# A change to a kernel

A Trainium2 kernel in raw Bass. Each change is traced through the code before it is run; then its result is given, and at the end why.

## The inputs

From the reference program:

~~~python
D_MODEL = 1024
BATCH = 1
SEQ = 1024
DEPTH = 2
N_META = 16
HEAD_DIM = 128
HA = 4
HB = 4
DA = HA * HEAD_DIM
DB = HB * HEAD_DIM
CONV_WIDTH = 4
CHUNK = 64
Q_BLOCK = 128
W_IN_COLS = 4 * DA + 2 * HA + 3 * DB
SSM_WIDTH = D_MODEL
GROUP = 16
N_GROUPS = SSM_WIDTH // GROUP
STATE = 64
D_FF = int(math.ceil(8 * D_MODEL / 3 / 256)) * 256
N_EVEN = (DEPTH + 1) // 2
N_ODD = DEPTH // 2
EPS = 1e-6
kernel_name = "hybrid_deltanet_stickbreak_s5_trunk"
~~~

The reference program's inputs, by name, type and shape:

~~~text
x: float32 [1, 1024, 1024]
meta_tokens: float32 [16, 1024]
norm_mix_pre: float32 [2, 1024]
norm_mix_post: float32 [2, 1024]
norm_ffn_pre: float32 [2, 1024]
norm_ffn_post: float32 [2, 1024]
ffn_w_gate: float32 [2, 1024, 2816]
ffn_w_up: float32 [2, 1024, 2816]
ffn_w_down: float32 [2, 2816, 1024]
hyb_w_in: float32 [1, 1024, 3592]
hyb_conv_w: float32 [1, 4, 1536]
dn_a_log: float32 [1, 4]
dn_dt_bias: float32 [1, 4]
dn_out_norm: float32 [1, 128]
hyb_w_out: float32 [1, 1024, 1024]
ssm_w_in: float32 [1, 1024, 1024]
ssm_lambda_re: float32 [1, 64, 64]
ssm_lambda_im: float32 [1, 64, 64]
ssm_log_step: float32 [1, 64]
ssm_b_re: float32 [1, 64, 64, 16]
ssm_b_im: float32 [1, 64, 64, 16]
ssm_c_re: float32 [1, 64, 16, 64]
ssm_c_im: float32 [1, 64, 16, 64]
ssm_d: float32 [1, 1024]
ssm_w_glu: float32 [1, 1024, 2048]
~~~

## The kernel

This version passes the check below. Parts that the changes do not touch are left out, as marked.

~~~python
from contextlib import ExitStack
import numpy as np
import concourse.bass as bass
from concourse import mybir
F32 = mybir.dt.float32
F32R = mybir.dt.float32r
I32 = mybir.dt.int32
ALU = mybir.AluOpType
ACT = mybir.ActivationFunctionType
P = 128
N_META, SEQ, D = 16, 1024, 1024
T = N_META + SEQ
KT = D // P
# ... lines 14 to 18 left out
CUTS = [(0, 352), (352, 344), (696, 344)]
# ... lines 20 to 29 left out
G_CH, STATE, CH = 16, 64, 8
# ... lines 31 to 37 left out
SLOTS = 6
# ... lines 39 to 85 left out
def cuts_of(r):
    return CUTS if r < 3 else LATE_CUTS
# ... lines 88 to 234 left out
def slots_of(name):
    return next((n, s) for phase, n, s in STREAM if phase == name)
def trunk(nc, xT, wstream, small_in, const_in, s5_in, outT):
    with ExitStack() as ctx:
# ... lines 239 to 249 left out
        x_hi = sb("x_hi", [P, KT, T], F32R)
        x_lo = sb("x_lo", [P, KT, T], F32R)
# ... lines 252 to 261 left out
        w_hi = sb("w_hi", [P, SLOTS, 1024], F32R)
        w_lo = sb("w_lo", [P, SLOTS, 1024], F32R)
# ... lines 264 to 277 left out
        psum = ctx.enter_context(nc.psum_tensor("psum", [P, 8, 512], F32))
        bank = [psum[:, i, :] for i in range(8)]
# ... lines 280 to 287 left out
        half_rows = [slice(0, HB), slice(HB, P)]
# ... lines 289 to 298 left out
        x_ready = sem("x_ready")
        group_done = sem("group_done")
# ... lines 301 to 303 left out
        nm_square = sem("nm_square")
        nm_log = sem("nm_log")
        nm_root = sem("nm_root")
        nm_resid = sem("nm_resid")
        nm_normed = sem("nm_normed")
        nm_high = sem("nm_high")
# ... lines 310 to 320 left out
        dn = {k: sem("dn_" + k) for k in (
# ... lines 322 to 324 left out
            "ks", "rhs", "vn", "vn_sb", "o", "kdv", "state", "o_scale", "o_norm", "o_t", "o_gated", "o_hi", "out")}
# ... lines 326 to 353 left out
        DOWN_BANKS = 3
        def glu_bank(t, v):
# ... lines 356 to 363 stand in the diff
            if r == 3:
                return glu_mul, 3 + 15 + 3 * (c + 1)
            return down_free, DOWN_BANKS + 24 * (PAIRS * r // 2 - 1) + 8 * c + 4 * (half + 1)
# ... lines 367 to 370 left out
        dve_chain_sem = sem("dve_chain")
        def last_reader(name, i, slot):
            if name.startswith("ffn"):
                turn = int(name[3:]) * PAIRS + i
                return (gu_done, turn * 6 + slot // 2 + 5) if slot < 4 else (down_done, turn * 24 + 25)
            if name == "gates":
                return group_done, GATE_GROUPS + 2
            if name == "ssm_in":
                return group_done, GROUPS_BEFORE[name] + (3 * slot + 15 if i else 8 + slot + 1)
            if name == "w_out_b" or (name == "glu_b" and i == 1):
                return group_done, GROUPS_BEFORE[name] + i * 18 + 12 + slot + 1
            at = GROUPS_BEFORE[name] + i * 12
            return group_done, at + (6 * (slot // 2) + 6 if name[:3] == "glu" else 3 * slot + 3)
        def split_value(name, i, j):
            return first_slab(name) + i * len(slots_of(name)[1]) + j + 3
        block = ctx.enter_context(nc.Block())
        @block.sync
        def _(sp):
            z = s5_views(carve)
            def load_win(m):
                s = m % 2
                sp.dma_start(z["a"][s][:, A_WIN:A_PH], s5_set[m][:, A_WIN:A_PH]).then_inc(s5[f"win_loaded{s}"], 16)
            def load_phases(m):
                s = m % 2
                sp.dma_start(z["a"][s][:, A_PH:N_SET_A], s5_set[m][:, A_PH:N_SET_A]).then_inc(s5[f"a_loaded{s}"], 16)
            def load_out_weights(m, s):
                sp.dma_start(z["b"][s], s5_set[m][:, N_SET_A:N_SET_ALL]).then_inc(s5[f"b_loaded{s}"], 16)
            def load_u(m):
                if m >= U_BUFS:
                    sp.wait_ge(s5["y"], m - U_BUFS + 1)
                if m < 4:
                    sp.wait_ge(u_stored[m], 16 * 4)
                else:
                    for h in range(3 * (m - 4), 3 * (m - 4) + 3):
                        sp.wait_ge(u_moved[h % 3], 16 * (h // 3 + 1))
                sp.dma_start(s5_u_in[m % U_BUFS].rearrange("p g j -> p (g j)"),
                             s5_u[m].rearrange("t (c g) j -> (t c) (g j)", g=GPT)).then_inc(s5[f"u_loaded{m % U_BUFS}"], 16)
            def load_y(m):
                sp.wait_ge(s5["y_stored"], 16 * (m + 2))
                sp.wait_ge(s5["gelu"], m + 1)
                sp.dma_start(z["yh"].rearrange("p (r j) -> p r j", r=CH),
                             s5_y[m].rearrange("(r c) (g j) -> (c g) r j", r=CH, g=GPT)
                             ).then_inc(s5["y_loaded"], 16)
            def copy_toeplitz(m):
                sp.wait_ge(s5["k_stored"], (m + 2) * (16 * CH))
                for t in range(CH):
                    sp.dma_start(s5_set[m][t * G_CH:t * G_CH + G_CH, A_TOEPLITZ:N_SET_ALL].rearrange("c (g w) -> c g w", g=GPT),
# ... lines 418 to 423 left out
            def s5_tile(m):
                s = m % 2
                if m + 2 < KT:
                    sp.wait_ge(s5["v"], m + 1)
                    load_win(m + 2)
                    sp.wait_ge(s5["x"], m + 1)
# ... lines 430 to 434 left out
                if m + 2 < KT:
                    sp.wait_ge(s5["y"], m + 1)
                    load_out_weights(m + 2, s)
            sp.dma_start(const[:, 0:2 * P], const_in[:, 0:2 * P]).then_inc(params_loaded, 16)
            sp.dma_start(small[:], small_in).then_inc(params_loaded, 16)
            for c in (1, 2):
                a, n = CUTS[c]
                sp.dma_start(first_h[c][:, :, 0:n], xT[:, :, a:a + n]).then_inc(first_loaded[c], 16)
            for at, end in ((C_INCL, C_LEVEL), (C_SEL, N_CONST_USED)):
                sp.dma_start(const[:, at:end], const_in[:, at:end]).then_inc(zeros_written, 16)
            masks = lambda x: x.rearrange("p (l c) -> p l c", c=P)
            for half, r in enumerate(half_rows):
                cols = slice(HB * half, HB * half + HB)
                at, end = C_LEVEL, C_LEVEL + P * (LEVELS - 1)
                sp.dma_start(masks(const[r, at:end])[:, :, 0:HB], masks(const_in[r, at:end])[:, :, cols]
                             ).then_inc(zeros_written, 16)
                sp.dma_start(const[r, end:end + HB], const_in[r, C_ID:C_ID + P][:, cols]).then_inc(zeros_written, 16)
            def by_channel(name, slab):
                return slab.rearrange("(g c) w -> c g w", g=GPT) if name[0:3] == "glu" else slab
            for name, count, slots in STREAM:
                base = first_slab(name)
                def load(i, name=name, slots=slots, base=base, js=range(SLOTS)):
                    for j, slot in list(enumerate(slots))[js.start:js.stop]:
                        n = base + i * len(slots) + j
                        sp.wait_ge(split_done, n + 1)
                        sp.dma_start(stage[:, slot % 2, :], by_channel(name, wstream[n])
                                     ).then_inc(stage_loaded[slot % 2], 16)
                if name == "ssm_in":
# ... lines 463 to 469 stand in the diff
                    load(1, js=range(2, 4))
                    s5_first_loads(1)
                    load_u(2)
                    load_u(3)
                elif name == "glu_a":
# ... lines 475 to 480 left out
                elif count == 1:
                    load(0)
                elif count == 2:
                    load(0)
                    load(1)
                elif name == "ffn0":
                    with sp.Fori(0, TOEPLITZ_LAG) as i:
                        load(i)
                    sp.wait_ge(zeros_written, 16 * 11)
                    with sp.Fori(TOEPLITZ_LAG, count) as i:
                        load(i)
                        copy_toeplitz(i - TOEPLITZ_LAG)
                else:
                    with sp.Fori(0, count) as i:
                        load(i)
        @block.gpsimd
        def _(pool):
# ... lines 498 to 500 left out
            def split(name, slots, i, before):
                for j, slot in enumerate(slots):
                    h = slot % 2
                    same = [s for s in slots if s % 2 == h]
                    use = stream_uses(name, lambda s: s % 2 == h) + i * len(same) + same.index(slot)
                    n = first_slab(name) + i * len(slots) + j
                    pool.wait_ge(stage_loaded[h], (use + 1) * 16)
                    if before is not None:
                        pool.wait_ge(*last_reader(before, i - 1, slot))
                    elif slot in last_of:
                        pool.wait_ge(*last_reader(*last_of[slot], slot))
# ... lines 512 to 518 left out
                    pool.tensor_tensor(per_block(w_hi[:, slot, :]), src, ones_block, ALU.mult).then_inc(high_split, 1)
                    pool.wait_ge(high_split, n + 1)
                    pool.tensor_tensor(per_block(w_lo[:, slot, :]), src, per_block(w_hi[:, slot, :]).bitcast(F32),
# ... lines 522 to 535 left out
            for name, count, slots in STREAM:
# ... lines 537 to 541 left out
                elif count > 2:
                    with pool.Fori(1, count) as i:
                        split(name, slots, i, name)
                for slot in slots:
                    last_of[slot] = (name, count - 1)
        @block.tensor
        def _(pe):
            mm = pe.matmul
            def gemm(out, slot, k, xk, cut, first, last, hi=x_hi, lo=x_lo):
                a, n = cut
                wk = slice(k * P, k * P + P)
                mm(out[:, 0:n], w_hi[:, slot, wk], hi[:, xk, a:a + n], start=first, stop=False)
                mm(out[:, 0:n], w_hi[:, slot, wk], lo[:, xk, a:a + n], start=False, stop=False)
                return mm(out[:, 0:n], w_lo[:, slot, wk], hi[:, xk, a:a + n], start=False, stop=last)
            def tile_groups(name, i, group0, js=None):
                _, slots = slots_of(name)
                for j, slot in list(enumerate(slots))[js or slice(None)]:
                    pe.wait_ge(split_done, split_value(name, i, j))
                    for c, cut in enumerate(CUTS):
                        g = group0 + (i * len(slots) + j) * len(CUTS) + c
                        pe.wait_ge(group_free, g + 1)
# ... lines 563 to 574 stand in the diff
                    pe.wait_ge(split_done, split_value(name, i, j))
                    pe.wait_ge(group_free, group0 + len(slots) * c + j + 1)
                    for k in range(KT):
                        last = gemm(bank[j], slots[j], k, k, CUTS[c], k == 0, k == KT - 1)
                    last.then_inc(group_done, 1)
            def glu_groups(name, i, item, pair, c, parts=(0, 1)):
                _, slots = slots_of(name)
                for v in parts:
# ... lines 583 to 585 left out
                    for k in range(KT):
                        last = gemm(glu_bank(item, v), slots[2 * pair + v], k, k, LATE_CUTS[c], k == 0, k == KT - 1)
                    last.then_inc(group_done, 1)
            def norm_sum(r, c, m):
                n = cuts_of(r)[c][1]
                e = norm_event(r, c, m)
# ... lines 592 to 604 stand in the diff
                    last = mm(sums[:, 0:n], ones, sq[k // 4][:, k % 4, 0:n], start=(k == 0), stop=(k == KT - 1))
                last.then_inc(nm_sum, 1)
            zb = s5_build_views(carve, A1)
            def build_turn(m, part):
                if part == 0:
                    pe.wait_ge(s5["m"], m + 1)
                pe.wait_ge(s5["win"], 2 * m + part + 1)
                for q in range(QP):
                    last = pe.transpose(bank[7][:, q * P:q * P + P], zb["m"][part][:, q, :], ident)
                last.then_inc(s5["win_t"], 1)
            def build_k(m):
                pe.wait_ge(s5["win"], 2 * m + 3)
                for q in range(QP):
                    o = bank[7][:, q * 2 * G_CH:(q + 1) * 2 * G_CH]
                    mm(o, zb["m"][0][:, q, :], zb["cc"][0][:, q, :, :], start=True, stop=False)
                    last = mm(o, zb["m"][1][:, q, :], zb["cc"][1][:, q, :, :], start=False, stop=True)
                last.then_inc(s5["k"], 1)
# ... lines 622 to 632 stand in the diff
                def down(i, c):
                    pe.wait_ge(split_done, split_value(name, i, 5))
                    pe.wait_ge(act_ready, (base + i) * 6 + 2 * c + 2)
                    for m in range(KT):
                        pe.wait_ge(down_free, (base + i) * 24 + c * 8 + m + 1)
                        b = bank[4 + (8 * c + m) % DOWN_BANKS]
                        slot = 4 + m // 4
                        for kk in range(2):
                            last = gemm(b, slot, kk * 4 + m % 4, kk, cuts_of(r)[c], kk == 0, kk == 1, act_hi, act_lo)
                        last.then_inc(down_done, 1)
                def pair(i):
                    for c in range(3):
# ... lines 645 to 660 stand in the diff
                with pe.Fori(1, end - 1) as i:
                    for c in range(3):
                        hidden(i, c, 0)
                        if layer == 0 and c == 1:
                            build_turn(i - 1, 0)
                        hidden(i, c, 1)
# ... lines 667 to 675 left out
                hidden(end, 0, 0)
                hidden(end, 0, 1)
                down(end - 1, 2)
                hidden(end, 1, 0)
                down(end, 0)
                hidden(end, 1, 1)
                norm_sum(r + 1, 0, 0)
                hidden(end, 2, 0)
# ... lines 684 to 686 left out
                hidden(end, 2, 1)
# ... lines 688 to 701 left out
            tile_groups("in_proj", 0, GATE_GROUPS, slice(1, 4))
# ... lines 703 to 710 left out
            def in_proj_steps(first, count):
                for at in range(first, first + count):
                    group, k = divmod(at, KT)
                    tile, c = divmod(group, len(CUTS))
# ... lines 715 to 721 left out
                    last = gemm(out, j, k, k, CUTS[c], k == 0, k == KT - 1)
                    if k == KT - 1:
                        last.then_inc(group_done, 1)
# ... lines 725 to 728 left out
            def heads(f):
                for h in range(HEADS):
                    last = f(h, slice(h * P, h * P + P))
                return last
            def dn_sum_k(n):
# ... lines 734 to 736 left out
                mm(b_x, ones, v["rk"], start=True, stop=True).then_inc(dn["sums"], 1)
            def dn_sum_q(n):
                pe.wait_ge(dn["squares"], 2 * n + 2)
                pe.wait_ge(dn["kd"], n + 1)
                mm(b_x, ones, v["rq"], start=True, stop=True).then_inc(dn["sums"], 1)
            def dn_bcast_g(n):
                if n:
                    pe.wait_ge(dn["qk"], n)
                heads(lambda h, hs: mm(b_y[:, hs], const[0:64, C_SEL + h * P:C_SEL + h * P + P], rows[0:64, n * P:n * P + P],
                                       start=True, stop=True)).then_inc(dn["bcast_g"], 1)
            def dn_bcast_b(n):
                if n:
                    pe.wait_ge(dn["vt"], n)
                heads(lambda h, hs: mm(b_z[:, hs], const[0:64, C_SEL + (4 + h) * P:C_SEL + (5 + h) * P],
                                       rows[0:64, n * P:n * P + P], start=True, stop=True)).then_inc(dn["bcast_b"], 1)
            def dn_kk(n):
                w = v[n % 2]
                pe.wait_ge(dn["kq"], n + 1)
                heads(lambda h, hs: mm(b_x[:, hs], w["k"][:, hs], w["kb"][:, hs], start=True, stop=True)
# ... lines 756 to 764 left out
            def dn_qk(n):
# ... lines 766 to 769 left out
                heads(lambda h, hs: mm(b_y[:, hs], w["k"][:, hs], w["q"][:, hs], start=True, stop=True)
# ... lines 771 to 819 left out
            def dn_ks(n):
# ... lines 821 to 825 left out
                heads(lambda h, hs: mm(b_s0[:, hs], w["kb"][:, hs], v["state"][:, hs], start=True, stop=True)
                      ).then_inc(dn["ks"], 1)
            def dn_vn(n):
# ... lines 829 to 831 left out
                heads(lambda h, hs: mm(b_s1[:, hs], w["u"][:, hs], w["vt"][:, hs], start=True, stop=True)).then_inc(dn["vn"], 1)
# ... lines 833 to 844 left out
            def dn_kdv(n):
                w = v[n % 2]
                pe.wait_ge(dn["kds"], n + 1)
                heads(lambda h, hs: mm(b_s1[:, hs], w["kds"][:, hs], w["t2"][:, hs], start=True, stop=True)
# ... lines 849 to 897 left out
            def sb_values(hd):
                pe.wait_ge(sk[f"loaded{hd % 2}"], 48 * (hd // 2 + 1))
                for n, j0 in enumerate(range(0, BLOCKS, 4)):
# ... lines 901 to 908 left out
            def sb_scores(g):
# ... lines 910 to 915 left out
                for a in range(0, nk, 512):
                    m = min(512, nk - a)
                    z = bank[2 * (i % 2) + a // 512]
                    last = mm(z[0:nq, 0:m], sv["q"][hd % 2][:, q0:q0 + nq], sv["k"][hd % 2][:, a:a + m],
                              start=True, stop=True)
                last.then_inc(sk["z"], 1)
            def sb_turn(g):
                _, nq, nk = query_block(g % BLOCKS)
                pe.wait_ge(sk["w"], g + 1)
                for n, j0 in enumerate(range(0, g % BLOCKS + 1, 4)):
# ... lines 926 to 932 left out
            def sb_out(g):
# ... lines 934 to 938 left out
                for j in range(i + 1):
                    w = min(P, nk - j * P)
                    last = mm(bank[6 + g % 2][:, 0:nq], sv["vt"][hd % 2][0:w, j * P:j * P + P],
# ... lines 942 to 965 left out
            def ssm_piece(i, c, tiles=range(4)):
                for j in tiles:
# ... lines 968 to 973 stand in the diff
            def ssm_late(hs):
                for h in hs:
# ... lines 976 to 978 left out
                    if h > 1:
                        pe.wait_ge(group_free, 6 + GROUPS_BEFORE["ssm_in"] + 12 + h - 1)
# ... lines 981 to 997 stand in the diff
                s, turn = m % 2, m // 2
                w = z["sets"][s]
# ... lines 1000 to 1002 left out
                for part in range(2):
                    for q in range(QP):
                        for b in range(2):
                            r = slice(STATE * b, STATE * b + STATE)
                            o = bank[q][r, part * NJ:part * NJ + NJ]
                            last = mm(o, w["win"][part][:, q, r], s5_u_in[m % U_BUFS][:, 2 * q + b, :], start=True, stop=True)
                last.then_inc(s5["v"], 1)
            def s5_outputs(m):
                s, turn = m % 2, m // 2
                w = z["sets"][s]
                half = [slice(STATE * b, STATE * b + STATE) for b in range(2)]
                pe.wait_ge(s5[f"b_loaded{s}"], (turn + 1) * 16)
                pe.wait_ge(s5["y_sb"], m + 1)
                js = slice(FIRST_Y, NJ)
                for q in range(QP):
                    o = [bank[4 + b][:, q * NY:q * NY + NY] for b in range(2)]
                    for b in range(2):
                        mm(o[b], w["t"][:, 2 * q + b, :], s5_u_in[m % U_BUFS][:, 2 * q + b, js], start=True, stop=False)
                    if q == 0:
                        pe.wait_ge(s5["x"], m + 1)
                    for b in range(2):
                        mm(o[b], w["wout"][0][half[b], q, :], z["x"][0][half[b], q, js], start=False, stop=False)
                    for b in range(2):
                        last = mm(o[b], w["wout"][1][half[b], q, :], z["x"][1][half[b], q, js], start=False, stop=True)
                last.then_inc(s5["y"], 1)
            def glu_steps(items, ks):
                for t in items:
                    for v in range(2):
                        j = 2 * (t // 3) + v
                        if ks.start == 0:
                            pe.wait_ge(split_done, split_value("glu_a", 0, j))
                        for k in ks:
                            pe.wait_ge(s5["lo"], k + 1)
                            last = gemm(glu_bank(t, v), slots_of("glu_a")[1][j], k, k, LATE_CUTS[t % 3], k == 0, k == KT - 1)
                        if ks.stop == KT:
                            last.then_inc(group_done, 1)
# ... lines 1039 to 1085 left out
        def _(act):
# ... lines 1087 to 1091 left out
            def norm_load(r, c):
                a, n = cuts_of(r)[c]
                if r == 4 and c == 2:
                    act.wait_ge(nm_stored[0], 16 * 7)
# ... lines 1096 to 1104 stand in the diff
                e = norm_event(r, c, m)
# ... lines 1106 to 1113 stand in the diff
                elif r:
                    act.wait_ge(nm_sum, e)
                for half in range(2):
# ... lines 1117 to 1122 stand in the diff
                e = norm_event(r, c, m)
                rs = sums_of(r, c)[:, 0:n]
                nc.scalar.preload_act_table_set("natural_log_exp_and_others")
                act.wait_ge(nm_sum, e + 1)
                A(rs, rs, ACT.Ln, scale=1.0 / D, bias=eps_col).then_inc(nm_log, 1)
                act.wait_ge(nm_log, e + 1)
                A(rs, rs, ACT.Exp, scale=-0.5).then_inc(nm_root, 1)
# ... lines 1130 to 1144 stand in the diff
                act.sem_inc(group_free, 1)
            for i in range(2):
# ... lines 1147 to 1154 left out
            norm_high(0, 0)
            norm_high(0, 1)
# ... lines 1157 to 1168 stand in the diff
                act.wait_ge(group_done, (1, 2, 5)[c])
                at = FRONT + a
# ... lines 1171 to 1174 left out
            tokens = slice(FRONT, T_ROWS)
# ... lines 1176 to 1183 left out
            def conv_tiles(i):
                for s in range(4):
# ... lines 1186 to 1188 left out
                    for c, (a, n) in enumerate(CUTS):
                        act.wait_ge(group_done, GATE_GROUPS + 3 * u + c + 1)
                        A(cb[par][:, 3 + a:3 + a + n], bank[(3 * s + c) % 6][:, 0:n], ACT.Copy).then_inc(group_free, 1)
# ... lines 1192 to 1196 left out
            def plain_tiles(first, func, scale=1.0):
                for u in (first, first + 1):
# ... lines 1199 to 1201 left out
                    for c, (a, n) in enumerate(CUTS):
                        act.wait_ge(group_done, GATE_GROUPS + 3 * u + c + 1)
# ... lines 1204 to 1225 left out
            A(early["half"], early["ang"], ACT.Sin, scale=0.5).then_inc(s5["act"], 1)
            plain_tiles(DZ + 2, ACT.Silu)
            plain_tiles(SQ, ACT.Copy, HD ** -0.5)
# ... lines 1229 to 1231 left out
            for i, at in enumerate((S_BRE, S_BIM, S_CRE, S_CIM)):
# ... lines 1233 to 1242 left out
            plain_tiles(SQ + 2, ACT.Copy, HD ** -0.5)
# ... lines 1244 to 1264 left out
            def filled_evac(group):
                tile, c = divmod(group, len(CUTS))
                a, n = CUTS[c]
# ... lines 1268 to 1271 left out
                act.wait_ge(group_done, g + 1)
                A(filled_out[u % 2][:, a:a + n], (bank[c] if tile == 0 else fill_bank)[:, 0:n], ACT.Copy
                  ).then_inc(group_free, 1)
                if c == len(CUTS) - 1:
# ... lines 1276 to 1286 left out
            A(v["cols"][:, 0:8, :], bank[6].rearrange("p (a b) -> p a b", b=64)[:, :, 0:HEADS], ACT.Copy)
            A(v["cols"][:, 8, :], bank[7][:, 0:HEADS], ACT.Copy).then_inc(cols_ready, 1)
# ... lines 1289 to 1318 left out
            def dn_vt(n):
# ... lines 1320 to 1322 left out
                A(v[n % 2]["vt"], b_z, ACT.Copy).then_inc(dn["vt"], 1)
            def dn_p_sb(n, lev):
                act.wait_ge(dn["p"], level_event(n, lev) + 1)
                r = half_rows[1] if lev == LEVELS - 1 else slice(0, P)
                A(v[n % 2]["p"][r], blocks2(b_p)[r], ACT.Copy).then_inc(dn["p_sb"], 1)
                filled_evac_at(n, lev)
            def dn_vn_sb(n):
                act.wait_ge(dn["vn"], n + 1)
                A(v[n % 2]["t2"], b_s1, ACT.Copy).then_inc(dn["vn_sb"], 1)
# ... lines 1332 to 1342 left out
            def dn_high(half):
                A(x_hi[:, 2 * half:2 * half + 2, :], dn_result[half], ACT.Copy).then_inc(dn["o_hi"], 1)
# ... lines 1345 to 1414 left out
            def sb_value_evac(hd):
                for n, j0 in enumerate(range(0, BLOCKS, 4)):
                    act.wait_ge(sk["w_t"], value_group(hd) + n + 1)
                    r, w = (slice(0, P), 4 * P) if n < 2 else (slice(0, TAIL), P)
                    A(sv["vt"][hd % 2][r, j0 * P:j0 * P + w], bank[4 + (value_group(hd) + n) % 2][r, 0:w], ACT.Copy
# ... lines 1420 to 1431 left out
            def sb_evac(g):
# ... lines 1433 to 1436 left out
                for n, j0 in enumerate(range(0, i + 1, 4)):
                    t = turn_group(g) + n
                    nj = min(4, i + 1 - j0)
                    k = slice(0, TAIL) if j0 == i else slice(0, P)
                    act.wait_ge(sk["w_t"], t + 1)
                    A(sv["wt"][g % 2][k, j0:j0 + nj, 0:nq],
                      bank[4 + t % 2][k, 0:nj * P].rearrange("p (j q) -> p j q", j=nj)[:, :, 0:nq], ACT.Copy
                      ).then_inc(sk["wt_sb"], 1)
            def sb_high(g):
                q0, nq, _ = query_block(g % BLOCKS)
                act.wait_ge(sk["o"], g + 1)
                A(x_hi[:, HEADS + g // BLOCKS, q0:q0 + nq], bank[6 + g % 2][:, 0:nq], ACT.Copy).then_inc(sk["o_hi"], 1)
# ... lines 1449 to 1465 left out
            def w_out_a():
                for s in range(2):
                    for c, (a, n) in enumerate(CUTS):
                        act.wait_ge(group_done, GROUPS_BEFORE["w_out_a"] + 3 * s + c + 1)
                        A(acc[:, s, a:a + n], bank[3 * s + c][:, 0:n], ACT.Copy).then_inc(group_free, 1)
            def w_out_b(c, js):
                a, n = CUTS[c]
                for j in js:
                    act.wait_ge(group_done, GROUPS_BEFORE["w_out_b"] + 6 * c + j + 1)
                    A(acc[:, 2 + j, a:a + n], bank[j][:, 0:n], ACT.Copy).then_inc(group_free, 1)
# ... lines 1476 to 1500 left out
            def ffn(layer, r):
                base = layer * PAIRS
                gate, f = ffn_views(carve)
                def step(i, st, first=False):
                    a, n = cuts_of(r)[st // 2]
# ... lines 1506 to 1512 left out
                    A(act_hi[:, st % 2, a:a + n], f[st % 2][:, 0:n], ACT.Copy).then_inc(act_high, 1)
# ... lines 1514 to 1517 left out
                def build_win(m, part):
                    act.wait_ge(s5["win_t"], 2 * m + part + 1)
                    if part == 0:
                        act.wait_ge(s5["set_stored"], 16 * m + 16)
                    A(zb["win"][part].rearrange("p q s -> p (q s)"), bank[7], ACT.Copy).then_inc(s5["win"], 1)
# ... lines 1523 to 1538 left out
                for st in (3, 4, 5):
                    step(0, st, True)
                if layer == 0:
# ... lines 1542 to 1548 stand in the diff
                            step(i, st)
                            if st in (2, 3):
                                build_win(i - 1, st - 2)
# ... lines 1552 to 1597 left out
            z = s5_views(carve)
            def ssm_evac(i, c, js):
                a, n = CUTS[c]
                for j in js:
                    g = GROUPS_BEFORE["ssm_in"] + 4 * c + j
                    ut = acc[:, j, a:a + n].rearrange("p (s j) -> p s j", s=CH)
                    act.wait_ge(nm_resid, 3 + c + 1)
                    act.wait_ge(group_done, g + 1)
                    A(ut.rearrange("p s j -> p j s"), bank[(4 * c + j) % 6][:, 0:n].rearrange("p (j s) -> p j s", s=CH),
                      ACT.Copy).then_inc(group_free, 1)
                    act.wait_ge(group_free, 6 + g + 1)
                    act.dma_start(s5_u[j][:, :, a // CH:(a + n) // CH].rearrange("s c j -> c s j"), ut
                                  ).then_inc(u_stored[j], 16)
            def ssm_late_evac(hs):
                for h in hs:
                    j, c = divmod(h, 3)
                    a, n = CUTS[c]
# ... lines 1615 to 1618 left out
                    act.wait_ge(group_done, g + 1)
                    A(ut.rearrange("p s j -> p j s"), bank[6 + h % 2][:, 0:n].rearrange("p (j s) -> p j s", s=CH),
                      ACT.Copy).then_inc(group_free, 1)
# ... lines 1622 to 1642 left out
            def s5_out(m):
                act.wait_ge(s5["y"], m + 1)
                act.wait_ge(s5["y_stored"], m * 16 + 16)
                A(z["y"].rearrange("p (q b) j -> p b q j", b=2), psum[:, 4:6, :].rearrange("p b (q j) -> p b q j", q=QP),
                  ACT.Copy).then_inc(s5["y_sb"], 1)
# ... lines 1648 to 1655 left out
            def s5_high(m):
                act.wait_ge(s5["gelu"], m + 2)
                A(x_hi[:, m, N_META:T], gelu_out[m % 2], ACT.Copy).then_inc(s5["hi"], 1)
# ... lines 1659 to 1681 left out
            def glu_sigmoid(items):
                for t in items:
                    n = LATE_CUTS[t % 3 if t < 15 else (t - 15) // 3][1]
                    act.wait_ge(group_done, GROUPS_BEFORE["glu_a"] + 2 * t + 2)
# ... lines 1686 to 1712 left out
        def _(dve):
            V = nc.vector
            ch = Chain(dve, dve_chain_sem)
            mul, sub, add = ALU.mult, ALU.subtract, ALU.add
            pre_w = [MIX_PRE, FFN_PRE, MIX_PRE + 8, FFN_PRE + 8]
            post_w = [None, MIX_POST, FFN_POST, MIX_POST + 8, FFN_POST + 8]
            def norm_scale(r, c, m):
                dve.wait_ge(nm_root, norm_event(r, c, m) + 1)
                return sums_of(r, c)[:, 0:cuts_of(r)[c][1]]
# ... lines 1722 to 1728 stand in the diff
                                                      scalar=small[:, at:at + 1], in1=rr, op0=mul, op1=mul)
                    ch(last)
                    ch.sync()
                    dve.wait_ge(nm_loaded[c % 2], 16 * (r + 1 if c == 1 else 2 * r + c // 2))
                    V.tensor_tensor(h[:, ks], h[:, ks], acc[:, ks, a:a + n], add).then_inc(nm_resid, 1)
            def norm_pre(r, c):
                n = cuts_of(r)[c][1]
                h, rr = first_h[c] if r == 0 else nv["h"][c % 2], norm_scale(r, c, 1)
                if r > 0:
                    dve.wait_ge(nm_stored[c % 2], 16 * (r if c == 1 else 2 * (r - 1) + c // 2 + 1))
                for k in range(KT):
# ... lines 1740 to 1752 stand in the diff
            for s_, k_ in ((act_f32, 2), (down_free, DOWN_BANKS), (conv_done, 2), (glu_mul, 3), (proj_out, 2)):
                for _i in range(k_):
# ... lines 1755 to 1764 left out
            norm_low(0, 0)
            norm_low(0, 1)
# ... lines 1767 to 1773 stand in the diff
            for i in range(2):
                ch(V.memset(cb[i][:, 0:3], 0.0))
            ch.sync()
            dve.wait_ge(gate_act, 1)
            tokens = slice(FRONT, T_ROWS)
# ... lines 1779 to 1804 left out
            def cmul(ore, oim, are, aim, bre, bim, t0, t1, conj=False):
# ... lines 1806 to 1811 left out
                tt(ore, ore, t0, add if conj else sub)
                tt(oim, oim, t1, sub if conj else add)
                ch.sync()
            def s5_early():
# ... lines 1816 to 1826 left out
                for part in (TWO_PI_A, TWO_PI_B, TWO_PI_C):
                    ch(V.scalar_tensor_tensor(out=z["ta"], in0=z["tb"], scalar=-part, in1=z["ta"], op0=mul, op1=add))
# ... lines 1829 to 1831 left out
                tt(z["ta"], z["half"], z["half"], mul)
# ... lines 1833 to 1865 left out
                tt(bre, bre, t0, sub)
                sm = lambda x, n, w: x.rearrange("p (n w) -> p n w", w=w)[:, 0:n, :]
                for have in (1, 2, 4):
                    o = slice(have + 1, 2 * have + 1)
# ... lines 1870 to 1872 left out
                for part in range(2):
                    for s in range(CH + 1):
                        ch(V.tensor_copy(z["pr"][part][:, :, s], z["pw"][part][:, CH - s, :]))
# ... lines 1876 to 1915 left out
            def dn_expo(n):
# ... lines 1917 to 1921 left out
                V.tensor_tensor(w["ecol"], h4(b_y)[:, :, P - 1], v["cols"][:, n, 0:HEADS], sub).then_inc(dn["expo"], 1)
# ... lines 1923 to 1926 left out
            def dn_beta(n):
# ... lines 1928 to 1931 left out
                if n > 1:
                    dve.wait_ge(dn["ks"], n - 1)
# ... lines 1934 to 1945 left out
            def dn_ident(n):
                w = v[n % 2]
                ch.sync()
                V.tensor_tensor(w["xt"], over_heads(ident_pair), w["m"][0], sub).then_inc(dn["ident_minus"], 1)
# ... lines 1950 to 1986 left out
            def dn_sub(n, lev):
# ... lines 1988 to 1994 left out
                if lev < min(end, LEVELS - 2):
                    V.tensor_tensor(w["x"], w["x"], blocks2(b_up), sub).then_inc(dn["x_new"], 1)
# ... lines 1997 to 1999 left out
                if end > lev:
                    V.tensor_tensor(w["x"][low], w["x"][low], blocks2(b_up)[low], sub).then_inc(dn["x_new"], 1)
# ... lines 2002 to 2008 left out
            def dn_rhs(n):
                w = v[n % 2]
                dve.wait_ge(dn["ks"], n + 1)
                dve.wait_ge(dn["vt"], n + 1)
                V.tensor_tensor(w["vt"], w["vt"], b_s0, sub).then_inc(dn["rhs"], 1)
# ... lines 2014 to 2036 left out
            def dn_low(half):
                heads2 = slice(2 * half, 2 * half + 2)
                dve.wait_ge(dn["o_hi"], half + 1)
# ... lines 2040 to 2121 left out
            def sb_low(g):
                q0, nq, _ = query_block(g % BLOCKS)
                dve.wait_ge(sk["o_hi"], g + 1)
                V.tensor_tensor(x_lo[:, HEADS + g // BLOCKS, q0:q0 + nq], bank[6 + g % 2][:, 0:nq],
                                x_hi[:, HEADS + g // BLOCKS, q0:q0 + nq].bitcast(F32), sub).then_inc(sk["o_lo"], 1)
# ... lines 2127 to 2138 left out
            def ffn(layer, r):
                base = layer * PAIRS
                gate, f = ffn_views(carve)
                def step(i, st):
# ... lines 2143 to 2148 left out
                    V.tensor_tensor(act_lo[:, st % 2, a:a + n], f[st % 2][:, 0:n],
                                    act_hi[:, st % 2, a:a + n].bitcast(F32), sub).then_inc(act_ready, 1)
# ... lines 2151 to 2306 left out
            def s5_low(m):
                dve.wait_ge(s5["hi"], m + 1)
                V.tensor_tensor(x_lo[:, m, N_META:T], gelu_out[m % 2], x_hi[:, m, N_META:T].bitcast(F32), sub).then_inc(s5["lo"], 1)
# ... lines 2310 to 2405 left out
~~~

## The check

Each version is built for the chip and then run in the instruction-level simulator with its race detector on. The run must end, and the outputs must be finite and agree with the reference within bounds. A version can fail by a data race, a semaphore race, a deadlock, NaN or inf, wrong values, a read of memory that it has not written, or a refusal by the build. The simulator fills memory that was never written with NaN and refuses most reads of bytes that still belong to an earlier tile.

## Change 1, to the kernel above

~~~diff
--- before.py
+++ after.py
@@ -356,8 +356,6 @@
             return bank[6 + v] if t == 2 else bank[2 * (t % 3) + v]
         def sums_of(r, c):
             return first_sums[c] if r == 0 else bank[0] if (r, c) == (4, 2) else norm_sums
-        def resid_parts(r, c):
-            return [slice(0, 4), slice(4, 8)] if (r, c) == (4, 2) else [slice(0, KT)]
         def acc_complete(r, c, half):
             if r == 1:
                 return group_free, 6 + GROUPS_BEFORE["w_out_b"] + 6 * (c + 1)
@@ -463,7 +461,7 @@
                     load(0)
                     load(1, js=range(0, 2))
                     sp.sem_inc(s5["gelu"], 1)
-                    sp.wait_ge(x_ready, 9)
+                    sp.wait_ge(x_ready, 18)
                     sp.wait_ge(s5["set_stored"], 16 * KT + 16)
                     sp.wait_ge(s5["t_stored"], 16 * CH * KT)
                     s5_first_loads(0)
@@ -563,12 +561,23 @@
                         for k in range(KT):
                             last = gemm(bank[(j * len(CUTS) + c) % 6], slot, k, k, cut, k == 0, k == KT - 1)
                         last.then_inc(group_done, 1)
+            def halved_gemm(out, slot, cut, piece):
+                a, n = cut
+                for k in range(KT):
+                    if k % 4 == 0:
+                        pe.wait_ge(nm_high, 2 * piece + k // 4 + 1)
+                    wk = slice(k * P, k * P + P)
+                    mm(out[:, 0:n], w_hi[:, slot, wk], x_hi[:, k, a:a + n], start=k == 0, stop=False)
+                    mm(out[:, 0:n], w_lo[:, slot, wk], x_hi[:, k, a:a + n], start=False, stop=False)
+                for k in range(KT):
+                    if k % 4 == 0:
+                        pe.wait_ge(x_ready, 2 * piece + k // 4 + 1)
+                    last = mm(out[:, 0:n], w_hi[:, slot, k * P:k * P + P], x_lo[:, k, a:a + n],
+                              start=False, stop=k == KT - 1)
+                return last
             def first_group(name, b, c):
                 pe.wait_ge(split_done, split_value(name, 0, 0))
-                pe.wait_ge(x_ready, c + 1)
-                for k in range(KT):
-                    last = gemm(bank[b], slots_of(name)[1][0], k, k, CUTS[c], k == 0, k == KT - 1)
-                last.then_inc(group_done, 1)
+                halved_gemm(bank[b], slots_of(name)[1][0], CUTS[c], c).then_inc(group_done, 1)
             def cut_groups(name, i, group0, c, js):
                 _, slots = slots_of(name)
                 for j in js:
@@ -592,13 +601,13 @@
                 sums, sq = sums_of(r, c), first_sq[c] if r == 0 else sq_halves
                 if r == 0:
                     if c == 2:
-                        pe.wait_ge(nm_normed, 1)
+                        pe.wait_ge(nm_normed, 2)
                 elif r == 4 and c == 2:
                     pe.wait_ge(act_f32, 12 * PAIRS + 1)
                 elif r == 4 and c:
-                    pe.wait_ge(nm_resid, 3 * (r - 1) + c)
+                    pe.wait_ge(nm_resid, 2 * (3 * (r - 1) + c))
                 elif r and not m:
-                    pe.wait_ge(nm_normed, 3 * r + c)
+                    pe.wait_ge(nm_normed, 2 * (3 * r + c))
                 for k in range(KT):
                     if k % 4 == 0:
                         pe.wait_ge(nm_square, 2 * e + k // 4 + 1)
@@ -622,11 +631,14 @@
             def ffn(layer, r):
                 name = f"ffn{layer}"
                 base = layer * PAIRS
-                def hidden(i, c, f):
+                def hidden(i, c, f, piece=None):
                     pe.wait_ge(split_done, split_value(name, i, 2 * f + 1))
                     step = (base + i) * 6 + 2 * c + f
                     pe.wait_ge(act_f32, step + 1)
                     for s in (2 * f, 2 * f + 1):
+                        if s == 0 and piece is not None:
+                            last = halved_gemm(bank[s], s, cuts_of(r)[c], piece)
+                            continue
                         for k in range(KT):
                             last = gemm(bank[s], s, k, k, cuts_of(r)[c], k == 0, k == KT - 1)
                     last.then_inc(gu_done, 1)
@@ -645,16 +657,13 @@
                         hidden(i, c, 0)
                         hidden(i, c, 1)
                 end = PAIRS - 1
-                pe.wait_ge(x_ready, 3 * r + 1)
-                hidden(0, 0, 0)
+                hidden(0, 0, 0, 3 * r)
                 norm_sum(r, 2, 0)
                 hidden(0, 0, 1)
-                pe.wait_ge(x_ready, 3 * r + 2)
-                hidden(0, 1, 0)
+                hidden(0, 1, 0, 3 * r + 1)
                 norm_sum(r, 2, 1)
                 hidden(0, 1, 1)
-                pe.wait_ge(x_ready, 3 * r + 3)
-                hidden(0, 2, 0)
+                hidden(0, 2, 0, 3 * r + 2)
                 hidden(0, 2, 1)
                 for c in range(3):
                     down(0, c)
@@ -968,6 +977,9 @@
                     pe.wait_ge(split_done, split_value("ssm_in", i, j))
                     g = GROUPS_BEFORE["ssm_in"] + 12 * i + 4 * c + j
                     pe.wait_ge(group_free, g + 1)
+                    if (i, j) == (0, 0):
+                        halved_gemm(bank[4 * c % 6], 0, CUTS[c], 6 + c).then_inc(group_done, 1)
+                        continue
                     for k in range(KT):
                         last = gemm(bank[(4 * c + j) % 6], j, k, k, CUTS[c], k == 0, k == KT - 1)
                     last.then_inc(group_done, 1)
@@ -981,17 +993,14 @@
                     for k in range(KT):
                         last = gemm(bank[6 + h % 2], j, k, k, CUTS[c], k == 0, k == KT - 1)
                     last.then_inc(group_done, 1)
-            pe.wait_ge(x_ready, 7)
             ssm_piece(0, 0, (0, 1))
             norm_sum(2, 1, 1)
             ssm_piece(0, 0, (2,))
             norm_sum(2, 2, 0)
             ssm_piece(0, 0, (3,))
-            pe.wait_ge(x_ready, 8)
             ssm_piece(0, 1, (0, 1, 2))
             norm_sum(2, 2, 1)
             ssm_piece(0, 1, (3,))
-            pe.wait_ge(x_ready, 9)
             ssm_piece(0, 2)
             z = s5_views(carve)
             def s5_states(m):
@@ -1096,9 +1105,9 @@
                 elif r == 0:
                     pass
                 elif c == 2:
-                    act.wait_ge(x_ready, 3 * r + 1)
+                    act.wait_ge(x_ready, 2 * (3 * r + 1))
                 elif r > 0:
-                    act.wait_ge(x_ready, 3 * (r - 1) + (3 if c == 0 else 2))
+                    act.wait_ge(x_ready, 2 * (3 * (r - 1) + (3 if c == 0 else 2)))
                 act.dma_start(nv["h"][c % 2][:, :, 0:n], stream_in[r][:, :, a:a + n]).then_inc(nm_loaded[c % 2], 16)
             def norm_square(r, c, m):
                 a, n = cuts_of(r)[c]
@@ -1106,8 +1115,6 @@
                 sq = first_sq[c] if r == 0 else sq_halves
                 if r == 0:
                     act.wait_ge(first_loaded[c], 16)
-                elif m:
-                    act.wait_ge(nm_resid, 3 * (r - 1) + c + 1)
                 x = first_h[c][:, :, 0:n] if r == 0 else nv["h"][c % 2][:, :, 0:n] if m else acc[:, :, a:a + n]
                 if r == 0 and c == 2:
                     act.wait_ge(nm_sum, 1)
@@ -1117,6 +1124,8 @@
                     ks = slice(4 * half, 4 * half + 4)
                     if r and not m:
                         act.wait_ge(*acc_complete(r, c, half))
+                    elif r:
+                        act.wait_ge(nm_resid, 2 * (3 * (r - 1) + c) + half + 1)
                     A(sq[half][:, :, 0:n], x[:, ks], ACT.Square).then_inc(nm_square, 1)
             def norm_root(r, c, m):
                 n = cuts_of(r)[c][1]
@@ -1130,15 +1139,18 @@
             def norm_store(r, c):
                 a, n = cuts_of(r)[c]
                 o = a - N_META if r == 4 else a
-                for part, ks in enumerate(resid_parts(r, c)):
-                    act.wait_ge(nm_resid, 3 * (r - 1) + c + 1 + part)
+                parts = [slice(0, 4), slice(4, 8)] if (r, c) == (4, 2) else [slice(0, KT)]
+                for ks in parts:
+                    act.wait_ge(nm_resid, 2 * (3 * (r - 1) + c) + ks.stop // 4)
                     act.dma_start(stream_out[r][:, ks, o:o + n], nv["h"][c % 2][:, ks, 0:n]
                                   ).then_inc(nm_stored[c % 2], 16)
             def norm_high(r, c):
                 a, n = cuts_of(r)[c]
-                act.wait_ge(nm_normed, 3 * r + c + 1)
                 h = first_h[c] if r == 0 else nv["h"][c % 2]
-                A(x_hi[:, :, a:a + n], h[:, :, 0:n], ACT.Copy).then_inc(nm_high, 1)
+                for half in range(2):
+                    ks = slice(4 * half, 4 * half + 4)
+                    act.wait_ge(nm_normed, 2 * (3 * r + c) + half + 1)
+                    A(x_hi[:, ks, a:a + n], h[:, ks, 0:n], ACT.Copy).then_inc(nm_high, 1)
             norm_load(0, 0)
             act.wait_ge(eps_ready, 3)
             for _i in range(6):
@@ -1157,12 +1169,12 @@
             norm_root(0, 2, 1)
             norm_high(0, 2)
             early = s5_tables(carve, S5_EARLY_AT)
-            act.wait_ge(x_ready, 3)
+            act.wait_ge(x_ready, 6)
             act.dma_start(early["par"], s5_in).then_inc(s5["params"], 16)
             rows = carve(0, T_ROWS)
             ga, gb = carve(T_ROWS, T_ROWS), carve(2 * T_ROWS, T_ROWS)
             nc.scalar.preload_act_table_set("natural_log_exp_and_others")
-            act.wait_ge(nm_normed, 3)
+            act.wait_ge(nm_normed, 6)
             ch(A(gate_col[0:4, :], small[0:4, A_LOG:A_LOG + 1], ACT.Exp))
             act.wait_ge(gate_dve, 1)
             for c, (a, n) in enumerate(CUTS):
@@ -1542,7 +1554,7 @@
                     act.sem_inc(s5["win"], 1)
                     act.sem_inc(s5["set_stored"], 16)
                     act.sem_inc(s5["k_stored"], 16 * CH)
-                    act.wait_ge(x_ready, 3 * r + 3)
+                    act.wait_ge(x_ready, 2 * (3 * r + 3))
                     load_tab(0)
                     with act.Fori(1, end - 1) as i:
                         for st in range(6):
@@ -1722,7 +1734,7 @@
             def norm_post(r, c):
                 a, n = cuts_of(r)[c]
                 h, rr = nv["h"][c % 2][:, :, 0:n], norm_scale(r, c, 0)
-                for ks in resid_parts(r, c):
+                for ks in (slice(0, 4), slice(4, 8)):
                     for k in range(ks.start, ks.stop):
                         at = post_w[r] + k
                         last = V.scalar_tensor_tensor(out=acc[:, k, a:a + n], in0=acc[:, k, a:a + n],
@@ -1740,13 +1752,16 @@
                     at = pre_w[r] + k
                     last = V.scalar_tensor_tensor(out=h[:, k, 0:n], in0=h[:, k, 0:n], scalar=small[:, at:at + 1],
                                                   in1=rr, op0=mul, op1=mul)
-                last.then_inc(nm_normed, 1)
+                    if k % 4 == 3:
+                        last.then_inc(nm_normed, 1)
             def norm_low(r, c):
                 a, n = cuts_of(r)[c]
-                dve.wait_ge(nm_high, 3 * r + c + 1)
                 h = first_h[c] if r == 0 else nv["h"][c % 2]
-                V.tensor_tensor(x_lo[:, :, a:a + n], h[:, :, 0:n], x_hi[:, :, a:a + n].bitcast(F32), sub
-                                ).then_inc(x_ready, 1)
+                for half in range(2):
+                    ks = slice(4 * half, 4 * half + 4)
+                    dve.wait_ge(nm_high, 2 * (3 * r + c) + half + 1)
+                    V.tensor_tensor(x_lo[:, ks, a:a + n], h[:, ks, 0:n], x_hi[:, ks, a:a + n].bitcast(F32), sub
+                                    ).then_inc(x_ready, 1)
             V.memset(sb_eps[:, 0:1], EPS).then_inc(eps_ready, 1)
             V.memset(sb_eps[:, 1:2], EPS * HD).then_inc(eps_ready, 1)
             V.memset(carve(18300, FRONT), 0.0).then_inc(eps_ready, 1)
@@ -1767,7 +1782,7 @@
             norm_pre(0, 2)
             norm_low(0, 2)
             cb, ct, po = conv_views(carve)
-            dve.wait_ge(x_ready, 3)
+            dve.wait_ge(x_ready, 6)
             ch(V.memset(keep, 1.0))
             ch.sync()
             ch(V.memset(keep.rearrange("p (b t) -> p b t", t=P)[:, :, 0:1], 0.0))
~~~

### Trace

1. Hunks in order.
- `resid_parts` removed (users: `norm_store`, `norm_post`).
- Sync: `x_ready` 9 becomes 18.
- `halved_gemm` added; `first_group` uses it, so PE waits on `nm_high` and `x_ready`.
- `norm_sum`: waits on `nm_normed` and `nm_resid` doubled.
- `hidden` takes `piece`; bank 0 goes through `halved_gemm`; three `x_ready` waits removed.
- `ssm_piece`: group (0,0) halved, banks 0, 4, 2; three `x_ready` waits removed.
- `norm_load`, `early`, gates, layer 0 `ffn`, `keep`: doubled thresholds.
- `norm_square`: the `nm_resid` wait moves into the half loop.
- `norm_high`, `norm_post`, `norm_pre`, `norm_low`: two increments per piece; `norm_store` waits for the new `nm_resid` counts.

2. Increment totals. `norm_post` runs for r = 1..4 and now raises `nm_resid` twice per piece, so piece (r,c) ends at 2*(3(r-1)+c)+2. Values: (1,0) gives 2, (2,1) gives 10, (4,2) gives 24. `norm_pre` raises `nm_normed` at `k % 4 == 3`, so at k = 3 and k = 7; `norm_high` and `norm_low` each raise their semaphore once per half. Piece (0,0) gives 1, 2; (2,0) gives 13, 14; (3,2) gives 23, 24. The halves occur in piece order, each semaphore having one incrementing engine, so no unrelated increment can satisfy a count.

3. Doubled waits. The `s5` start wait was 9, end of (2,2): 18 matches. `norm_load(1,0)` needs (0,2) finished: 2*3 = 6. `norm_load(2,1)` needs (1,1): 2*(3+2) = 10. `norm_load(2,2)` needs (2,0): 14. The gates, `early` and `keep` need three pieces: 6. `norm_sum(0,2)` needs piece 0 normed: 2. `norm_sum(4,1)` needs (4,0): 2*(9+1) = 20. All agree. `norm_store` uses `ks.stop // 4`: a full slice gives 8//4 = 2, and (4,2) gives 1 then 2, i.e. 23 and 24. Its DMA count is unchanged, so `16 * 7` still fits.

4. Is there an `nm_resid` wait that was not doubled? Yes: `act.wait_ge(nm_resid, 3 + c + 1)` in `ssm_evac`. It meant (2,c) complete; now 4, 5, 6 are met when r = 1 finishes, whereas 8, 10, 12 would be needed. The copy that follows writes `acc[:, j, a:a + n]`, which DVE reads in `V.tensor_tensor(h[:, ks], h[:, ks], acc[:, ks, a:a + n], add)`. This is a candidate write-after-read race.

5. Follow the next line: `act.wait_ge(group_done, g + 1)` with g the group (0,c,j). PE raises that only after group (0,c,0) passes `halved_gemm(..., 6 + c)`, whose last wait is `x_ready` at 2*(6+c)+2: 14, 16, 18. The second `norm_low(2,c)` half waits for `nm_high`, hence `nm_normed`, hence `norm_pre(2,c)`. That waits for `nm_root`, then `nm_sum`, then both squares of m = 1, each preceded by `act.wait_ge(nm_resid, 2 * (3 * (r - 1) + c) + half + 1)`. For (2,0) these are 7 and 8. Both DVE reads of `acc` are therefore complete before the ACT write. The stale wait is redundant, and the chain of semaphores closes the race for every c and j.

6. `halved_gemm` arithmetic. Piece 3: k = 0 waits `nm_high` 7, k = 4 waits 8; the second loop waits `x_ready` 7 and 8. Products are hi*hi and lo*hi for all k, then hi*lo: the same 24 terms as `gemm`. `start` is true only on the first matmul and `stop` only on the last, so one accumulation group covers the output. The widest cut is 352 columns, inside 512. Per the Trainium skill's PSUM rules, a later `first_mm` in the same bank would reset the bits; nothing is interleaved into that bank within the function. Operands are the same F32R views as before, so they stay legal.

7. Are the weights present? `hidden` waits for slab `2 * f + 1` = 1, `ssm_piece` and `first_group` for slab 0; the weight halves are covered as before. In `hidden`, `continue` leaves `last` to be replaced by s = 1, which raises `gu_done` once; PE matmuls complete in program order.

8. PE now starts writing a bank after `nm_high` instead of `x_ready`. Could the prior reader still be active? For FFN bank 0 the first `act_f32` waits are met by the two initial increments, so the norm chain protected the bank. `nm_high` half 0 is raised by ACT after all its earlier compute, and it follows DVE's k = 3 op of `norm_pre`, so earlier DVE work is covered too. Of the DVE work no longer covered, k = 4..7 and `norm_low` have as their only PSUM operand `rr`, in `first_sums` or `norm_sums`. For `ssm_in` the remaining `group_free` wait stays. Definitions of `first_sums`, `norm_sums` and the calls to `first_group` are left out, so bank equality cannot be checked; six initial `group_free` credits and `% 6` banks are consistent with sums outside 0..5.

9. Half overlap in SBUF. ACT reads `h[:, 0:4]` while DVE normalises `h[:, 4:8]`: disjoint. ACT squares half 0 while DVE adds half 1: disjoint, and `norm_pre` rewrites `h` only after both squares through `nm_root`. PE reads `x_hi` half 0 while ACT writes half 1; `x_lo` half 0 while DVE writes half 1: disjoint. Old x_hi readers for the cut precede the accumulated result that `nm_root` depends on.

10. `norm_post` with two halves repeats `ch(last)`, `ch.sync()` and the `nm_loaded` wait; the second wait is already met. The add reads `acc` only after the sync, so a chained same-engine read-after-write stays fenced.

11. New waiting cycle? PE reaches the former `x_ready` values at the same or a later program point; ACT and DVE waits are on half steps of events waited for already. DVE `norm_low` half 0 needs ACT half 0, which needs k = 3, issued earlier on DVE. No cycle appears.

12. Forecast: the stale `nm_resid` wait is the one real mismatch and is covered by `group_done`. The riskiest new access is PE's early write at `nm_high`, for which `pe.wait_ge(nm_high, 2 * piece + k // 4 + 1)` carries the earlier orderings; the hidden sums banks remain a small doubt. A pass is expected.

Verdict before the run: it passes the check (chance of passing: 80 in 100).

### Result

The version failed with a data race.

~~~text
PsumBankConflict: PSUM bank conflict (core 0): PE WRITE(psum) and the earlier DVE READ(psum) both use PSUM bank 7, partitions 0-31, and nothing orders them: the earlier instruction is DVE instruction #816 and engine PE is only synchronized with DVE instructions through #812.
Prior Instruction I-15981 : DVE TensorScalarPtr out=[dt.float32@area_set+7280:[[19264, 128], [1, 352]]] in=[dt.float32@area_set+7280:[[19264, 128], [1, 352]], dt.float32@small_set+23:[[115, 128], [1, 1]], dt.float32@psum_set+3584:[[4096, 128], [1, 352]]] op0=AluOpType.mult reverse0=False op1=AluOpType.mult reverse1=False apply_transpose=False is_tensor_scalar_addr=False is_scalar_tensor_tensor=True is_tensor_tensor_scan=False negate_second_output=False  update:S[dve_chain]++1
Current Instruction I-5436 :  PE Matmult wait:S[nm_square]>=9 out=[dt.float32@psum_set+3584:[[4096, 128], [1, 352]]] in=[dt.float32@area_set+13952:[[19264, 128], [1, 352]], dt.float32@const_set+128:[[2304, 128], [1, 128]]] start_tensor_calc=True stop_tensor_calc=False tile_size=(128, 128) tile_position=(0, 0) 
~~~

## Trying a fix

The earlier instruction is DVE #816, which updates `dve_chain` and reads bank 7 as `in1`, over 352 columns. That is likely `norm_post(1, 0)` at k = 7. PE, waiting for `nm_square` 9 (event 4, k = 0; likely `norm_sum(1, 0, 1)`), overwrites bank 7 and is ordered only through #812. Counting back, #813 to #816 are k = 4..7, and #812 is the first half's add. `norm_square` formerly waited for the whole residual. Its new wait, `2 * (3 * (r - 1) + c) + half + 1`, lets half 0 release PE while `norm_post` still reads `rr`. PE needs both residual halves before its m = 1 sum; waiting there keeps ACT's early square. `ssm_evac` keeps the undoubled count `3 + c + 1`, harmless by step 5, mended too.

~~~diff
--- before.py
+++ after.py
@@ -609,4 +609,6 @@
                 elif r and not m:
                     pe.wait_ge(nm_normed, 2 * (3 * r + c))
+                elif r:
+                    pe.wait_ge(nm_resid, 2 * (3 * (r - 1) + c + 1))
                 for k in range(KT):
                     if k % 4 == 0:
@@ -1614,5 +1616,5 @@
                     g = GROUPS_BEFORE["ssm_in"] + 4 * c + j
                     ut = acc[:, j, a:a + n].rearrange("p (s j) -> p s j", s=CH)
-                    act.wait_ge(nm_resid, 3 + c + 1)
+                    act.wait_ge(nm_resid, 2 * (3 + c + 1))
                     act.wait_ge(group_done, g + 1)
                     A(ut.rearrange("p s j -> p j s"), bank[(4 * c + j) % 6][:, 0:n].rearrange("p (j s) -> p j s", s=CH),
~~~

For piece (1, 0) PE now waits for `nm_resid` 2, raised after k = 7 has read bank 7, so the write follows every read of `rr`. The second add depends on the m = 0 root and the load, not on the m = 1 sum, so no cycle appears. The doubled `ssm_evac` count again names the piece's end. What remains is a later race from `halved_gemm` starting at `nm_high`, or a stale count in left-out lines; a pass is likely. Chance of passing: 80 in 100.

The patched version passed the check.

The pass bears out that PE's m = 1 write needed ordering behind the reads of `rr` in both halves; the patched version was not run on a chip. The patch cures the race. It gives up overlap of PE's first four m = 1 matmuls with `norm_post`'s second half, and its count also covers an add that reads no PSUM. Waiting in `norm_square` would also hold back ACT's half 0. The `ssm_evac` hunk was not tested alone. `norm_event` and the definition of `norm_sums` are left out, so the names of the two calls stay an inference; the bank, the two engines and the missing order stand in the message itself.

## Why change 1 failed

The deciding rule is the Trainium skill's, on its PSUM page: a TensorE write and a VectorE read in one bank and quadrant at once collide, with error 1004 and mostly wrong read data. Before the change, the whole-residual wait ahead of both squares protected `rr`. A chip would raise that error if the two accesses overlap in time, and `rr` could also be overwritten.

The trace in hindsight. Step 9 is true of the SBUF slices but stopped short: "ACT squares half 0 while DVE adds half 1: disjoint." It did not follow `nm_square` on to PE, whose matmul overwrites the sums that DVE still needs. Step 10 fenced only `acc` and passed over `rr`, though `norm_post` now reads it after a piece's first `nm_resid` increment. Step 8 named `rr` in `norm_sums`, but only for the `norm_pre` window. Step 12 was false: the stale wait was not "the one real mismatch", and the write at `nm_high` was not the access that failed.

Listing what the removed `act.wait_ge(nm_resid, 3 * (r - 1) + c + 1)` protected would have shown it: it stood before both squares, so PE's m = 1 write came after all of `norm_post`. In `norm_sum` as change 1 left it, no branch waits for r = 1, c = 0, m = 1, and `sums_of(r, c)` takes no `m`.

Steps 4 and 5 found the undoubled `nm_resid` wait in `ssm_evac` and closed it through `group_done`; the recount (7 and 8 for piece (2,0)) holds. The patched version doubles it to 8, 10, 12.

To carry over. When a wait on a whole result is split into halves, follow the first half's signal through every later engine, and check that none of them overwrites an operand, such as a shared PSUM sum, that the second half still reads, and that no other engine enters a PSUM bank and quadrant while the second half still uses it.
